# A change to a kernel

A Trainium2 kernel in Tile for eight cores. Each change is traced through the code before it is run; then its result is given, and at the end why.

## The inputs

From the reference program:

~~~python
D_MODEL = 1024
BATCH = 1
SEQ = 512
DEPTH = 1
SSM_EXPAND = 2
SSM_D_INNER = SSM_EXPAND * D_MODEL
SSM_HEAD_DIM = 64
SSM_N_HEADS = SSM_D_INNER // SSM_HEAD_DIM
SSM_N_GROUPS = 8
SSM_D_STATE = 128
SSM_CHUNK = 128
SSM_CONV_DIM = SSM_D_INNER + 2 * SSM_N_GROUPS * SSM_D_STATE
GDN_HEAD_K = 128
GDN_HEAD_V = 128
GDN_N_QK_HEADS = D_MODEL // GDN_HEAD_K
GDN_N_V_HEADS = 2 * GDN_N_QK_HEADS
GDN_KEY_DIM = GDN_N_QK_HEADS * GDN_HEAD_K
GDN_VAL_DIM = GDN_N_V_HEADS * GDN_HEAD_V
GDN_CHUNK = 64
GDN_CONV_DIM = 2 * GDN_KEY_DIM + GDN_VAL_DIM
CONV_K = 4
MLP_HIDDEN = 4 * D_MODEL
EPS = 1e-6
IN_SPLIT_SIZES = (SSM_D_INNER, SSM_CONV_DIM, SSM_N_HEADS, GDN_CONV_DIM, GDN_VAL_DIM,
                  GDN_N_V_HEADS, GDN_N_V_HEADS, D_MODEL, D_MODEL)
IN_PROJ_DIM = sum(IN_SPLIT_SIZES)
kernel_name = "hybrid_ssd_gdn_sandwich_adaln_block"
_first_inputs = setup_float32
_narrow_inputs = setup_float32
~~~

The reference program's inputs, by name, type and shape, before any split over the cores:

~~~text
x: bfloat16 [1, 512, 1024]
c: bfloat16 [1, 1024]
w_ada: bfloat16 [1, 1024, 6144]
b_ada: bfloat16 [1, 6144]
norm_mix_pre: bfloat16 [1, 1024]
norm_mix_post: bfloat16 [1, 1024]
w_in: bfloat16 [1, 1024, 14400]
ssm_conv_w: bfloat16 [1, 4, 4096]
ssm_conv_b: bfloat16 [1, 4096]
ssm_dt_bias: bfloat16 [1, 32]
ssm_A_log: bfloat16 [1, 32]
ssm_D: bfloat16 [1, 32]
ssm_norm_w: bfloat16 [1, 2048]
gdn_conv_w: bfloat16 [1, 4, 4096]
gdn_dt_bias: bfloat16 [1, 16]
gdn_A_log: bfloat16 [1, 16]
gdn_norm_w: bfloat16 [1, 128]
w_ssm_up: bfloat16 [1, 2048, 1024]
w_gdn_up: bfloat16 [1, 2048, 1024]
w_out: bfloat16 [1, 1024, 1024]
norm_mlp_pre: bfloat16 [1, 1024]
norm_mlp_post: bfloat16 [1, 1024]
w_mlp_up: bfloat16 [1, 1024, 4096]
w_mlp_down: bfloat16 [1, 4096, 1024]
~~~

## The kernel

This version passes the check below.

~~~python
import numpy as np
import ml_dtypes
import concourse.bass as bass
from concourse import mybir
BF = mybir.dt.bfloat16
F32 = mybir.dt.float32
U8 = mybir.dt.uint8
ACT = mybir.ActivationFunctionType
ALU = mybir.AluOpType
GROUPS = [list(range(8))]
EPS = 1e-6
S8 = ("core_a", "core_b", "hbm")
O_Z, O_X, O_B, O_C, O_DT = 0, 2048, 4096, 5120, 6144
O_Q, O_K, O_V, O_ZG, O_BG, O_AG, O_GS, O_GG = 6176, 7200, 8224, 10272, 12320, 12336, 12352, 13376
def input_shard_spec():
    return {
        "ssm_dt_bias": (None, S8), "ssm_A_log": (None, S8), "ssm_D": (None, S8),
        "gdn_dt_bias": (None, S8), "gdn_A_log": (None, S8), "ssm_norm_w": (None, S8),
        "w_mlp_up": (None, None, S8), "w_mlp_down": (None, S8, None),
    }
def _consts():
    i = np.arange(128)
    k, s = i[:, None], i[None, :]
    ident = (k == s)
    upper = (k <= s)
    lower = (k > s)
    ones = np.ones((128, 128))
    nstrict = -(k > s).astype(np.float32)
    em = np.zeros((128, 4, 2, 128))
    for r in range(8):
        for a in range(16):
            for t in range(4):
                for h in range(2):
                    em[r * 16 + a, t, h, h * 64 + t * 16 + a] = 1
    cb = np.concatenate([m.astype(np.float32) for m in (ident, upper, lower, ones, nstrict)] + [em.reshape(128, 1024)], 1)
    msk = np.zeros((128, 14, 128), np.uint8)
    for l in range(7):
        b = 1 << l
        m = ((k // b) % 2 == 1) & (s // b == k // b - 1)
        msk[:, 2 * l] = m
        msk[:, 2 * l + 1] = m.T
    pair = ((k % 64) == (s % 64)).astype(np.float32)
    half = np.zeros((128, 2, 128), np.float32)
    half[:, 0, :64] = 1
    half[:, 1, 64:] = 1
    cf = np.concatenate([ident.astype(np.float32), pair, half.reshape(128, 256)], 1).astype(np.float32)
    return cb.astype(ml_dtypes.bfloat16), msk.reshape(128, 14 * 128), cf
def kernel(tc, ins, outs):
    nc = tc.nc
    V, A, P, T = nc.vector, nc.scalar, nc.gpsimd, nc.tensor
    PW = nc.gpsimd
    out = outs[0]
    cb_np, msk_np, cf_np = _consts()
    cb_d = nc.inline_tensor(cb_np, name="cst_bf")
    mk_d = nc.inline_tensor(msk_np, name="cst_u8")
    cf_d = nc.inline_tensor(cf_np, name="cst_f32")
    pidg = nc.gpsimd.partition_id()
    with tc.sbuf_pool(name="ar", bufs=1) as AR, tc.sbuf_pool(name="w", bufs=1) as W, tc.sbuf_pool(name="sm", bufs=2) as SM, \
            tc.psum_pool(name="pa", bufs=3) as PA, tc.psum_pool(name="pb", bufs=3) as PB, tc.psum_pool(name="pc", bufs=2) as PC:
        S0 = 68 * 1024 + 256
        def at(off_kb, shape, dt, name):
            return AR.tile(shape, dt, name=name, offset=int(off_kb * 1024))
        def sat(off_kb, shape, dt, name):
            return AR.tile(shape, dt, name=name, offset=S0 + int(off_kb * 1024))
        def psa(dt=F32, n=512):
            return PA.tile([128, n], dt, name="psa", tag="psa")
        def psc(dt=F32, n=512):
            return PC.tile([128, n], dt, name="psc", tag="psc")
        def psb(dt=F32, n=512):
            return PB.tile([128, n], dt, name="psb", tag="psb")
        ctiny = W.tile([128, 8], F32, name="ctiny")
        V.memset(ctiny[:, 0:1], EPS)
        V.memset(ctiny[:, 1:2], 1.0)
        V.memset(ctiny[:, 2:6], -0.5)
        V.memset(ctiny[:, 6:7], EPS * EPS * 128)
        c_eps, c_one, c_mh, c_ee = ctiny[:, 0:1], ctiny[:, 1:2], ctiny[:, 2:6], ctiny[:, 6:7]
        xt = [at(12 + 2 * t, [128, 1024], BF, f"xt{t}") for t in range(4)]
        def x_load(t):
            nc.sync.dma_start(out=xt[t][:], in_=ins["x"][0, t * 128:(t + 1) * 128, :])
        cT = W.tile([128, 8], BF, name="cT")
        nc.sync.dma_start(out=cT[:], in_=ins["c"][0].rearrange("(k p) -> p k", p=128))
        x_load(0)
        pid = nc.sync.partition_id()
        wada = at(0, [128, 8, 3, 256], BF, "wada")
        bT = W.tile([128, 3, 2], BF, name="bT")
        mpre = W.tile([128, 8], BF, name="mpre")
        cb = W.tile([128, cb_np.shape[1]], BF, name="cb")
        pida = nc.scalar.partition_id()
        def ada_load(j):
            nc.sync.dma_start(out=wada[:, :, j, :],
                              in_=ins["w_ada"][0][:, bass.ds(pid * 256 + j * 2048, 256)].rearrange("(k p) c -> p k c", p=128))
        def bada_load(j):
            nc.scalar.dma_start(out=bT[:, j, :], in_=ins["b_ada"][0, bass.ds(pida * 256 + j * 2048, 256)].rearrange("(h p) -> p h", p=128))
        bada_load(0)
        A.preload_act_table_set("natural_log_exp_and_others")
        ada_load(0)
        x_load(1)
        nc.sync.dma_start(out=cb[:, 0:640], in_=cb_d[:, 0:640])
        x_load(2)
        x_load(3)
        nc.sync.dma_start(out=mpre[:], in_=ins["norm_mix_pre"][0].rearrange("(k p) -> p k", p=128))
        cf = W.tile([128, cf_np.shape[1]], F32, name="cf")
        ident, upper, lower, ones, nstrict = [cb[:, i * 128:(i + 1) * 128] for i in range(5)]
        em = cb[:, 640:1664].rearrange("p (i h m) -> p i h m", i=4, h=2)
        identf, pair = cf[:, 0:128], cf[:, 128:256]
        half = cf[:, 256:512].rearrange("p (h m) -> p h m", h=2)
        crow = W.tile([128, 128], BF, name="crow")
        rows = W.tile([128, 128], BF, name="rows")
        V.memset(crow[:], 0.0)
        P.memset(rows[:], 0.0)
        R_SCW, R_GCW, R_SCB = 0, 16, 32
        R_MPOST, R_LPRE, R_LPOST, R_SNW, R_GNW = 0, 8, 16, 24, 26
        scw, gcw = ins["ssm_conv_w"][0], ins["gdn_conv_w"][0]
        def two(src, n):
            return src.rearrange("t (b c) -> t b c", b=2)[:, :, bass.ds(pidg * n, n)]
        for r, n, src in (
                (R_GCW, 8, two(gcw[:, 0:2048], 128)),
                (R_GCW + 8, 8, gcw[:, bass.ds(pidg * 256 + 2048, 256)].rearrange("t (b c) -> t b c", b=2)),
                (R_SCW, 8, scw[:, bass.ds(pidg * 256, 256)].rearrange("t (b c) -> t b c", b=2)),
                (R_SCW + 8, 8, two(scw[:, 2048:4096], 128)),
                (R_SCB, 2, ins["ssm_conv_b"][0:1, bass.ds(pidg * 256, 256)].rearrange("o (a c) -> (o a) c", c=128)),
                (R_SCB + 2, 2, two(ins["ssm_conv_b"][0:1, 2048:4096], 128))):
            nc.gpsimd.dma_start(out=crow[r:r + n, :], in_=src)
        def conv_row(ti):
            return (R_SCW if ti < 4 else R_GCW) + ((ti % 4) // 2) * 8 + ti % 2
        vec = W.tile([128, 16], BF, name="vec")
        for off, n, nm in ((0, 2, "gdn_dt_bias"), (2, 4, "ssm_dt_bias"), (6, 2, "gdn_A_log"), (8, 4, "ssm_A_log")):
            nc.sync.dma_start(out=vec[:, off:off + n], in_=ins[nm][0:1, :].broadcast_to([128, n]))
        win = ins["w_in"][0]
        def wload(name, n, off, o):
            t = at(o, [128, 8, n], BF, name)
            nc.sync.dma_start(out=t[:], in_=win[:, bass.ds(pid * n + off, n)].rearrange("(k p) c -> p k c", p=128))
            return t
        wsm = at(20, [128, 8, 8], BF, "wsm")
        for o, n, off in ((0, 2, O_AG), (2, 4, O_DT), (6, 2, O_BG)):
            nc.sync.dma_start(out=wsm[:, :, o:o + n], in_=win[:, bass.ds(pid * n + off, n)].rearrange("(k p) c -> p k c", p=128))
        wk = wload("wk", 128, O_K, 20.25)
        wq = wload("wq", 128, O_Q, 22.25)
        wv = wload("wv", 256, O_V, 24.25)
        mk = W.tile([128, 14, 128], U8, name="mk")
        nc.sync.dma_start(out=mk[:], in_=mk_d[:, :].rearrange("p (a b) -> p a b", a=14))
        wB = wload("wB", 128, O_B, 28.25)
        wC = wload("wC", 128, O_C, 30.25)
        wx = wload("wx", 256, O_X, 32.25)
        nc.sync.dma_start(out=vec[:, 12:16], in_=ins["ssm_D"][0:1, :].broadcast_to([128, 4]))
        wz = wload("wz", 256, O_Z, 48)
        wzg = wload("wzg", 256, O_ZG, 52)
        ada_load(1)
        ada_load(2)
        wgs = wload("wgs", 128, O_GS, 56)
        wgg = wload("wgg", 128, O_GG, 58)
        nc.sync.dma_start(out=cb[:, 640:1664], in_=cb_d[:, 640:1664])
        nc.sync.dma_start(out=cf[:], in_=cf_d[:, :])
        xo = sat(22, [64, 1024], BF, "xo")
        nc.sync.dma_start(out=xo[:], in_=ins["x"][0, bass.ds(pid * 64, 64), :])
        for r, n, src in (
                (R_GNW, 1, ins["gdn_norm_w"][0:1, :]),
                (R_SNW, 2, ins["ssm_norm_w"][0].rearrange("(a c) -> a c", c=128)),
                (R_MPOST, 8, ins["norm_mix_post"][0].rearrange("(a c) -> a c", c=128)),
                (R_LPRE, 8, ins["norm_mlp_pre"][0].rearrange("(a c) -> a c", c=128)),
                (R_LPOST, 8, ins["norm_mlp_post"][0].rearrange("(a c) -> a c", c=128))):
            nc.sync.dma_start(out=rows[r:r + n, :], in_=src)
        wguB = W.tile([128, 8, 1024], BF, name="wguB")
        wguA = at(0, [128, 8, 1024], BF, "wguA")
        def wgu_load(t, q):
            for hf in range(2):
                nc.sync.dma_start(out=t[:, hf * 4:hf * 4 + 4, :], in_=ins["w_gdn_up"][0, q * 1024 + hf * 512:q * 1024 + hf * 512 + 512, :].rearrange("(k p) c -> p k c", p=128))
        wgu_load(wguB, 1)
        wguk = [wguA[:, k, :] for k in range(8)] + [wguB[:, k, :] for k in range(8)]
        def exchange(dst, src, stream=None, **kw):
            with tc.collective(replica_groups=GROUPS, shared_outs=[dst], sems=1, stream=stream) as cc:
                (recv,) = cc.sems
                inc = cc.remote_dma_broadcast_einops(dst, src, remote_sem=recv, **kw)
                cc.wait_inc(recv, inc, acquire=[dst])
        with tc.manual_schedule(engines={mybir.EngineType.PE, mybir.EngineType.Activation, mybir.EngineType.DVE, mybir.EngineType.Pool}):
            cs = SM.tile([128, 8], F32, name="cs")
            A.activation(cs[:], cT[:], ACT.Exp, scale=-1.0)
            V.tensor_scalar_add(cs[:], cs[:], 1.0)
            V.reciprocal(cs[:], cs[:])
            cact = SM.tile([128, 8], BF, name="cact")
            V.tensor_mul(cact[:], cs[:], cT[:])
            def mod_part(j0, n, name):
                ps = psb(F32, 8)
                for j in range(j0, j0 + n):
                    for hf in range(2):
                        c_ = (j - j0) * 2 + hf
                        for k in range(8):
                            T.matmul(ps[:, c_:c_ + 1], wada[:, k, j, hf * 128:hf * 128 + 128], cact[:, k:k + 1], start=k == 0, stop=k == 7)
                loc = W.tile([128, 2 * n], F32, name=name + "l")
                V.tensor_add(loc[:], ps[:, 0:2 * n], bT[:, j0:j0 + n, :].rearrange("p j h -> p (j h)"))
                full = W.tile([128, 8, 2 * n], F32, name=name)
                exchange(full[:], loc[:], repeat="R p f -> S p R f")
                return full
            hT = at(60, [128, 8, 512], BF, "hT")
            tps = [(psa if k < 2 else psc)(BF, 1024) for k in range(4)]
            xss = [SM.tile([128, 1], F32, name=f"ss{t}") for t in range(4)]
            xrs = [SM.tile([128, 1], F32, name=f"rs{t}") for t in range(4)]
            def x_sq(t):
                junk = sat(6 + 2 * t, [128, 1024], BF, f"junk{t}")
                if t % 2 == 0:
                    A.activation(junk[:], xt[t][:], ACT.Square, scale=1.0 / 32, accum_out=xss[t][:])
                else:
                    V.scalar_tensor_tensor(junk[:], xt[t][:], 1.0 / 1024, xt[t][:], ALU.mult, ALU.mult, accum_out=xss[t][:])
            def x_rs(t):
                A.activation(xrs[t][:], xss[t][:], ACT.Ln, bias=c_eps)
                A.activation(xrs[t][:], xrs[t][:], ACT.Exp, scale=-0.5)
            def x_tr(t):
                xn = sat(2 + 2 * (t % 2), [128, 1024], BF, f"xn{t}")
                V.tensor_scalar_mul(xn[:], xt[t][:], xrs[t][:])
                for k in range(8):
                    T.transpose(tps[k // 2][:, (k % 2) * 512 + t * 128:(k % 2) * 512 + t * 128 + 128], xn[:, k * 128:(k + 1) * 128], ident)
            modA = mod_part(0, 1, "modA")
            hps = psb()
            def heat(n):
                for _ in range(n):
                    T.matmul(hps[:], ident, cb[:, 0:512], start=True, stop=True)
            x_sq(0)
            x_rs(0)
            x_tr(0)
            heat(4)
            x_sq(1)
            x_rs(1)
            x_sq(2)
            x_tr(1)
            heat(1)
            x_sq(3)
            x_rs(2)
            x_tr(2)
            x_rs(3)
            x_tr(3)
            heat(3)
            def bc(ap, n):
                return ap.unsqueeze(1).broadcast_to([128, n, ap.shape[-1]])
            eA = SM.tile([128, 6], F32, name="eA")
            A.activation(eA[:], vec[:, 6:12], ACT.Exp)
            sh1 = W.tile([128, 8], F32, name="sh1")
            S1 = W.tile([128, 8], F32, name="S1")
            V.scalar_tensor_tensor(S1[:], modA[:, 4:8, :].rearrange("p r h -> p (r h)"), 1.0, mpre[:], ALU.add, ALU.mult)
            V.tensor_copy(sh1[:], modA[:, 0:4, :].rearrange("p r h -> p (r h)"))
            def evict(k, act):
                src = tps[k // 2][:, (k % 2) * 512:(k % 2) * 512 + 512]
                if act:
                    A.activation(hT[:, k, :], src, ACT.Identity, bias=sh1[:, k:k + 1], scale=S1[:, k:k + 1])
                else:
                    V.tensor_scalar(hT[:, k, :], src, S1[:, k:k + 1], sh1[:, k:k + 1], ALU.mult, ALU.add)
            for k in (0, 1, 4):
                evict(k, True)
            for k in (2, 3, 6, 7, 5):
                evict(k, False)
            cr_ps = psb(BF, 128)
            T.transpose(cr_ps[:], crow[:], ident)
            cprm = W.tile([128, 128], BF, name="cprm")
            V.tensor_copy(cprm[:], cr_ps[:])
            cpb = W.tile([128, 4], F32, name="cpb")
            V.tensor_copy(cpb[:], cr_ps[:, R_SCB:R_SCB + 4])
            dg = at(36.25, [128, 8, 4, 128], BF, "dg")
            def mk_dg(ti, eng):
                r = conv_row(ti)
                cw = cprm[:, r:r + 8].rearrange("p (j b) -> p j b", b=2)[:, :, 0:1].broadcast_to([128, 4, 128])
                eng.tensor_tensor(dg[:, ti], bc(ident, 4), cw, ALU.mult)
            mk_dg(5, V)
            mk_dg(4, V)
            TT = sat(14, [128, 4, 2, 128], BF, "TT")
            RR = sat(16, [128, 4, 2, 128], BF, "RR")
            for g in range(2):
                V.tensor_copy(TT[:, 2 * g:2 * g + 2].rearrange("p c h l -> p (c h) l"), bc(ident, 4))
                V.tensor_copy(RR[:, 2 * g:2 * g + 2].rearrange("p c h l -> p (c h) l"), bc(ident, 4))
            def proj(wt, off):
                ps = psa()
                for i, k in enumerate((0, 2, 3, 1, 6, 7, 4, 5)):
                    T.matmul(ps[:], wt[:, k, off:off + 128], hT[:, k, :], start=i == 0, stop=i == 7)
                return ps
            coff = {"kT": 18, "qT": 19, "vT0": 20, "vT1": 21, "kn": 22, "qn": 23, "BT": 28, "CT": 29, "xT0": 30, "xT1": 31}
            def conv_in(ps, ti):
                ci = SM.tile([128, 516], BF, name="ci", bufs=3)
                V.memset(ci[:, 0:4], 0.0)
                if ti >= 4:
                    V.tensor_copy(ci[:, 4:516], ps[:])
                else:
                    A.copy(ci[:, 4:516], ps[:])
                return ci
            def conv_mm(ci, ti, name):
                p2 = psa()
                for j in range(4):
                    T.matmul(p2[:], dg[:, ti, j, :], ci[:, j + 1:j + 513], start=j == 0, stop=j == 3)
                return p2
            def conv_out(p2, ti, name):
                o = sat(coff[name], [128, 512], BF, name)
                if ti < 4:
                    A.activation(o[:], p2[:], ACT.Silu, bias=cpb[:, ti:ti + 1])
                else:
                    A.activation(o[:], p2[:], ACT.Silu)
                return o
            def conv(wt, off, ti, name):
                return conv_out(conv_mm(conv_in(proj(wt, off), ti), ti, name), ti, name)
            pk = proj(wk, 0)
            sps = psb()
            for c in range(4):
                for k in range(8):
                    T.matmul(sps[:, c * 8:c * 8 + 8], hT[:, k, c * 128:(c + 1) * 128], wsm[:, k, :], start=k == 0, stop=k == 7)
            pq = proj(wq, 0)
            sv = sps[:, 0:32].rearrange("p (c e) -> p c e", e=8)
            raw = SM.tile([128, 4, 6], F32, name="raw")
            V.tensor_tensor(raw[:], sv[:, :, 0:6], bc(vec[:, 0:6], 4), ALU.add)
            ax = SM.tile([128, 4, 6], F32, name="ax")
            V.scalar_tensor_tensor(ax[:], raw[:], -1.0, raw[:], ALU.mult, ALU.max)
            A.activation(ax[:], ax[:], ACT.Exp, scale=-1.0)
            A.activation(ax[:], ax[:], ACT.Ln, bias=c_one)
            sp = W.tile([128, 4, 6], F32, name="sp")
            V.scalar_tensor_tensor(sp[:], raw[:], 0.0, ax[:], ALU.max, ALU.add)
            av = W.tile([128, 4, 6], F32, name="av")
            V.scalar_tensor_tensor(av[:], sp[:], -1.0, bc(eA[:], 4), ALU.mult, ALU.mult)
            beta = W.tile([128, 4, 2], F32, name="beta")
            A.activation(beta[:], sv[:, :, 6:8], ACT.Exp, scale=-1.0)
            V.tensor_scalar_add(beta[:], beta[:], 1.0)
            V.reciprocal(beta[:], beta[:])
            avb = W.tile([128, 24], BF, name="avb")
            V.tensor_copy(avb[:, 0:8].rearrange("p (c h) -> p c h", h=2), av[:, :, 0:2])
            V.tensor_copy(avb[:, 8:24].rearrange("p (c h) -> p c h", h=4), av[:, :, 2:6])
            wps = psb()
            T.matmul(wps[:, 0:24], lower, avb[:], start=True, stop=True)
            T.matmul(wps[:, 24:48], upper, avb[:], start=True, stop=True)
            wsE = W.tile([128, 48], F32, name="wsE")
            A.activation(wsE[:], wps[:, 0:48], ACT.Exp)
            wsG, wsS = wsE[:, 0:8].rearrange("p (c h) -> p c h", h=2), wsE[:, 8:24].rearrange("p (c h) -> p c h", h=4)
            ecG = wsE[:, 24:32].rearrange("p (c h) -> p c h", h=2)
            ck = conv_in(pk, 5)
            DTg = sat(40, [128, 4, 2, 128], BF, "DTg")
            EBg = sat(42, [128, 4, 2, 128], BF, "EBg")
            DTs = sat(44, [128, 4, 4, 128], BF, "DTs")
            EBs = sat(48, [128, 4, 4, 128], BF, "EBs")
            DN = sat(0, [128, 4, 2, 128], BF, "DN")
            def masked(eng, t, mask, lo):
                eng.tensor_tensor(t[:], bc(mask, 8), avb[:, lo:lo + 8].unsqueeze(2).broadcast_to([128, 8, 128]), ALU.mult)
                return t
            def decay(dst, st, src, q, pool=psb):
                d = pool()
                T.matmul(d[:], st, src[:, q * 4:q * 4 + 4, :].rearrange("p a l -> p (a l)"), start=True, stop=True)
                A.activation(dst, d[:], ACT.Exp)
            fl = lambda t, c, n: t[:, c:c + n].rearrange("p c h l -> p (c h l)")
            aU = masked(V, sat(32, [128, 8, 128], BF, "aU"), upper, 0)
            aL = masked(P, sat(34, [128, 8, 128], BF, "aL"), lower, 0)
            mk_dg(6, P)
            mk_dg(7, P)
            p2k = conv_mm(ck, 5, "kT")
            cq = conv_in(pq, 4)
            p2q = conv_mm(cq, 4, "qT")
            pv0 = proj(wv, 0)
            kT = conv_out(p2k, 5, "kT")
            qT = conv_out(p2q, 4, "qT")
            def tok_sumsq(src, name):
                sq = SM.tile([128, 512], BF, name="sq")
                V.tensor_mul(sq[:], src[:], src[:])
                ps = psb(F32, 4)
                for c in range(4):
                    T.matmul(ps[:, c:c + 1], sq[:, c * 128:(c + 1) * 128], ones[:, 0:1], start=True, stop=True)
                o = W.tile([128, 4], F32, name=name)
                V.tensor_scalar_add(o[:], ps[:], EPS)
                return o
            ksq = tok_sumsq(kT, "ksq")
            rk2 = W.tile([128, 4], F32, name="rk2")
            V.reciprocal(rk2[:], ksq[:])
            rk1 = W.tile([128, 4], F32, name="rk1")
            P.tensor_tensor(rk1[:], ksq[:], c_mh, ALU.pow)
            def e2(ap):
                return ap.unsqueeze(2).broadcast_to([128, 4, 2])
            bk2 = W.tile([128, 4, 2], F32, name="bk2")
            V.tensor_tensor(bk2[:], beta[:], e2(rk2[:]), ALU.mult)
            NA = sat(2, [128, 4, 2, 128], BF, "NA")
            AT = sat(4, [128, 4, 2, 128], BF, "AT")
            QE = sat(6, [128, 4, 2, 128], BF, "QE")
            VB = sat(8, [128, 4, 2, 128], BF, "VB")
            KBE = sat(10, [128, 4, 2, 128], BF, "KBE")
            KD = sat(12, [128, 4, 2, 128], BF, "KD")
            def b2(ap, n=2):
                return ap.unsqueeze(1).broadcast_to([128, n, 128])
            def dmm(st, src, q, pool):
                d = pool()
                T.matmul(d[:], st, src[:, q * 4:q * 4 + 4, :].rearrange("p a l -> p (a l)"), start=True, stop=True)
                return d
            dN = [dmm(upper, aL, q, psb) for q in range(2)]
            for q in range(2):
                A.activation(fl(DN, 2 * q, 2), dN[q][:], ACT.Exp)
            kk = psc()
            for c in range(4):
                T.matmul(kk[:, c * 128:(c + 1) * 128], kT[:, c * 128:(c + 1) * 128], kT[:, c * 128:(c + 1) * 128], start=True, stop=True)
            kkm = SM.tile([128, 4, 128], BF, name="kkm", bufs=1)
            V.tensor_tensor(kkm[:], kk[:].rearrange("p (c l) -> p c l", c=4), bc(nstrict, 4), ALU.mult)
            for c in range(4):
                for h in range(2):
                    V.scalar_tensor_tensor(NA[:, c, h, :], DN[:, c, h, :], bk2[:, c, h:h + 1], kkm[:, c, :], ALU.mult, ALU.mult)
            qk = psc()
            for c in range(4):
                T.matmul(qk[:, c * 128:(c + 1) * 128], kT[:, c * 128:(c + 1) * 128], qT[:, c * 128:(c + 1) * 128], start=True, stop=True)
            for q in range(2):
                decay(fl(DTg, 2 * q, 2), lower, aU, q)
            for q in range(2):
                decay(fl(EBg, 2 * q, 2), ones, aU, q)
            qkm = sat(36, [128, 4, 128], BF, "qkm")
            V.tensor_tensor(qkm[:], qk[:].rearrange("p (c l) -> p c l", c=4), bc(upper, 4), ALU.mult)
            be2 = W.tile([128, 4, 2], F32, name="be2")
            P.tensor_tensor(be2[:], bk2[:], ecG, ALU.mult)
            bv = W.tile([128, 4, 2], F32, name="bv")
            P.tensor_tensor(bv[:], beta[:], e2(rk1[:]), ALU.mult)
            Dc = W.tile([128, 2], F32, name="Dc")
            for i in range(2):
                for hh in range(2):
                    P.tensor_copy(Dc[hh * 64:hh * 64 + 64, i:i + 1], vec[hh * 64:hh * 64 + 64, 12 + 2 * i + hh:13 + 2 * i + hh])
        aUs = [masked(P, sat(28 + 2 * i, [128, 8, 128], BF, f"aUs{i}"), upper, 8 + 8 * i) for i in range(2)]
        for ti in (2, 3, 0, 1):
            mk_dg(ti, P)
        for j in (1, 2):
            bada_load(j)
        modB = mod_part(1, 2, "modB")
        wgu_load(wguA, 0)
        wup = W.tile([128, 8, 512], BF, name="wup")
        nc.sync.dma_start(out=wup[:], in_=ins["w_mlp_up"][0].rearrange("(k p) c -> p k c", p=128))
        prob = lambda t, g: t[:, 2 * g:2 * g + 2].rearrange("p c h l -> p (c h) l")
        for l in range(7):
            for g in range(2):
                n_, t_, r_ = prob(NA, g), prob(TT, g), prob(RR, g)
                p1 = psb()
                p1v = p1[:].rearrange("p (a l) -> p a l", a=4)
                if l == 0:
                    V.copy_predicated(t_, b2(mk[:, 0, :], 4), n_)
                    for q in range(4):
                        T.matmul(p1v[:, q, :], n_[:, q, :], ident, start=True, stop=True)
                    V.copy_predicated(r_, b2(mk[:, 1, :], 4), p1v)
                    continue
                for q in range(4):
                    T.matmul(p1v[:, q, :], n_[:, q, :], r_[:, q, :], start=True, stop=True)
                pp = SM.tile([128, 4, 128], BF, name="pp")
                A.activation(pp[:], p1v, ACT.Copy)
                p2 = psb()
                p2v = p2[:].rearrange("p (a l) -> p a l", a=4)
                for q in range(4):
                    T.matmul(p2v[:, q, :], t_[:, q, :], pp[:, q, :], start=True, stop=True)
                if l < 6:
                    p3 = psb()
                    p3v = p3[:].rearrange("p (a l) -> p a l", a=4)
                    for q in range(4):
                        T.matmul(p3v[:, q, :], pp[:, q, :], t_[:, q, :], start=True, stop=True)
                V.copy_predicated(r_, b2(mk[:, 2 * l + 1, :], 4), p2v)
                if l < 6:
                    V.copy_predicated(t_, b2(mk[:, 2 * l, :], 4), p3v)
        qsq = tok_sumsq(qT, "qsq")
        V.tensor_scalar_mul(qsq[:], qsq[:], EPS * 128)
        with tc.manual_schedule(engines={mybir.EngineType.Activation}):
            for c in range(4):
                decay(fl(DTs, c, 1), lower, aUs[c // 2], c % 2, psc)
                decay(fl(EBs, c, 1), ones, aUs[c // 2], c % 2, psc)
            pv1 = proj(wv, 128)
            vT = [conv_out(conv_mm(conv_in(pv0, 6), 6, "vT0"), 6, "vT0")]
            vT.append(conv_out(conv_mm(conv_in(pv1, 7), 7, "vT1"), 7, "vT1"))
        for c in range(4):
            sl = slice(c * 128, (c + 1) * 128)
            V.tensor_tensor(AT[:, c], DTg[:, c], b2(qkm[:, c, :]), ALU.mult)
            tp = psc(BF, 384)
            T.transpose(tp[:, 0:128], kT[:, sl], ident)
            T.transpose(tp[:, 128:256], vT[0][:, sl], ident)
            T.transpose(tp[:, 256:384], vT[1][:, sl], ident)
            for h in range(2):
                if c > 0:
                    A.activation(KBE[:, c, h, :], tp[:, 0:128], ACT.Copy, scale=be2[:, c, h:h + 1])
                if c < 3:
                    A.activation(KD[:, c, h, :], tp[:, 0:128], ACT.Copy, scale=wsG[:, c, h:h + 1])
                A.activation(VB[:, c, h, :], tp[:, 128 + h * 128:256 + h * 128], ACT.Copy, scale=bv[:, c, h:h + 1])
        for c in range(1, 4):
            P.tensor_tensor(QE[:, c], EBg[:, c], b2(qT[:, c * 128:(c + 1) * 128]), ALU.mult)
        ST = [[W.tile([128, 128], BF, name=f"ST{h}_{i}") for i in range(2)] for h in range(2)]
        oT = [sat(24 + h, [128, 512], BF, f"oT{h}") for h in range(2)]
        for c in range(4):
            for h in range(2):
                if c > 0:
                    wp = psb(F32, 128)
                    T.matmul(wp[:], KBE[:, c, h, :], RR[:, c, h, :], start=True, stop=True)
                    wT = SM.tile([128, 128], BF, name="wT")
                    A.mul(wT[:], wp[:], -1.0)
                vp = psb(F32, 128)
                T.matmul(vp[:], RR[:, c, h, :], VB[:, c, h, :], start=True, stop=c == 0)
                if c > 0:
                    T.matmul(vp[:], wT[:], ST[h][c % 2][:], start=False, stop=True)
                vn = SM.tile([128, 128], BF, name="vn")
                V.tensor_copy(vn[:], vp[:])
                op = psb(F32, 128)
                if c > 0:
                    T.matmul(op[:], ST[h][c % 2][:], QE[:, c, h, :], start=True, stop=False)
                T.matmul(op[:], vn[:], AT[:, c, h, :], start=c == 0, stop=True)
                A.copy(oT[h][:, c * 128:(c + 1) * 128], op[:])
                if c < 3:
                    sp_ = psb(F32, 128)
                    T.matmul(sp_[:], KD[:, c, h, :], vn[:], start=True, stop=True)
                    nxt = ST[h][(c + 1) % 2]
                    if c == 0:
                        V.tensor_copy(nxt[:], sp_[:])
                    else:
                        V.scalar_tensor_tensor(nxt[:], ST[h][c % 2][:], EBg[:, c, h, 127:128], sp_[:], ALU.mult, ALU.add)
        pr_ps = psb(BF, 128)
        T.transpose(pr_ps[:], rows[:], ident)
        prm = W.tile([128, 128], F32, name="prm")
        V.tensor_copy(prm[:], pr_ps[:])
        BT = conv(wB, 0, 2, "BT")
        CT = conv(wC, 0, 3, "CT")
        xT = [conv(wx, 128 * i, i, f"xT{i}") for i in range(2)]
        yT = [sat(34 + i, [128, 512], BF, f"yT{i}") for i in range(2)]
        Sst = [W.tile([128, 4, 64], BF, name=f"Sst{i}") for i in range(2)]
        def ssd_chunk(c):
            sl = slice(c * 128, (c + 1) * 128)
            cps = psc(F32, 128)
            T.matmul(cps[:], BT[:, sl], CT[:, sl], start=True, stop=True)
            cbm = SM.tile([128, 128], BF, name="cbm")
            V.tensor_mul(cbm[:], cps[:], upper)
            MM = SM.tile([128, 4, 128], BF, name="MM")
            V.tensor_tensor(MM[:], DTs[:, c], b2(cbm[:], 4), ALU.mult)
            tp = psc(BF, 384)
            T.transpose(tp[:, 0:128], xT[0][:, sl], ident)
            T.transpose(tp[:, 128:256], xT[1][:, sl], ident)
            T.transpose(tp[:, 256:384], BT[:, sl], ident)
            xd = SM.tile([128, 4, 64], BF, name="xd")
            V.tensor_tensor(xd[:], tp[:, 0:256].rearrange("p (h q) -> p h q", h=4),
                            sp[:, c, 2:6].unsqueeze(2).broadcast_to([128, 4, 64]), ALU.mult)
            if c < 3:
                xw = SM.tile([128, 4, 64], BF, name="xw")
                V.tensor_tensor(xw[:], xd[:], wsS[:, c, :].unsqueeze(2).broadcast_to([128, 4, 64]), ALU.mult)
                Bs = SM.tile([128, 128], BF, name="Bs")
                A.copy(Bs[:], tp[:, 256:384])
            if c > 0:
                CE = SM.tile([128, 4, 128], BF, name="CE")
                P.tensor_tensor(CE[:], EBs[:, c], b2(CT[:, sl], 4), ALU.mult)
            for i in range(2):
                yp = psc(F32, 128)
                for hh in range(2):
                    h = 2 * i + hh
                    o = yp[hh * 64:hh * 64 + 64, :]
                    T.matmul(o, xd[:, h, :], MM[:, h, :], start=True, stop=c == 0)
                    if c > 0:
                        T.matmul(o, Sst[c % 2][:, h, :], CE[:, h, :], start=False, stop=True)
                V.scalar_tensor_tensor(yT[i][:, sl], xT[i][:, sl], Dc[:, i:i + 1], yp[:], ALU.mult, ALU.add)
            if c < 3:
                sps_ = psc(F32, 256)
                T.matmul(sps_[:], Bs[:], xw[:].rearrange("p h q -> p (h q)"), start=True, stop=True)
                nxt = Sst[(c + 1) % 2]
                pv = sps_[:].rearrange("p (h q) -> p h q", h=4)
                if c == 0:
                    A.copy(nxt[:], pv)
                else:
                    V.tensor_tensor(nxt[:], Sst[c % 2][:], EBs[:, c, :, 127:128].broadcast_to([128, 4, 64]), ALU.mult)
                    V.tensor_tensor(nxt[:], nxt[:], pv, ALU.add)
        def silu_proj(wt, dst, o):
            for i in range(2):
                ps = proj(wt, 128 * i)
                t = sat(o + i, [128, 512], BF, f"{dst}{i}")
                A.activation(t[:], ps[:], ACT.Silu)
                yield t
        gy = W.tile([128, 8, 4, 64], BF, name="gy")
        ygs = gy[:, :, 0:2, :]
        gyd = W.tile([128, 8, 4, 64], BF, name="gyd")
        ygd, gdst = gyd[:, :, 0:2, :], gyd[:, :, 2:4, :]
        v8 = lambda ap: ap.rearrange("p (s t) -> p s t", s=8)
        ssd_chunk(0)
        zg = list(silu_proj(wzg, "zg", 26))
        zws, gsq = [], []
        for h in range(2):
            zw = SM.tile([128, 512], BF, name="zw")
            V.tensor_scalar_mul(zw[:], zg[h][:], prm[:, R_GNW:R_GNW + 1])
            V.tensor_mul(zw[:], zw[:], oT[h][:])
            zws.append(zw)
            sq = SM.tile([128, 512], BF, name="sq")
            V.tensor_mul(sq[:], oT[h][:], oT[h][:])
            gsq.append(sq)
        ssd_chunk(1)
        for h in range(2):
            ps = psb(F32, 4)
            for c in range(4):
                T.matmul(ps[:, c:c + 1], gsq[h][:, c * 128:(c + 1) * 128], ones[:, 0:1], start=True, stop=True)
            t = SM.tile([128, 4], F32, name="nt")
            V.scalar_tensor_tensor(t[:], ps[:], 1.0 / 128, qsq[:], ALU.mult, ALU.add)
            P.tensor_tensor(t[:], t[:], c_mh, ALU.pow)
            rb = psb()
            for c in range(4):
                dd = SM.tile([128, 128], BF, name="dd")
                A.mul(dd[:], ident, t[:, c:c + 1])
                T.matmul(rb[:, c * 128:(c + 1) * 128], ones, dd[:], start=True, stop=True)
            V.tensor_tensor(ygs[:, :, h, :], v8(zws[h][:]), v8(rb[:]), ALU.mult)
        ssd_chunk(2)
        ssd_chunk(3)
        for i, w_ in enumerate((wgs, wgg)):
            ps = proj(w_, 0)
            th = sat(38 + i, [128, 512], BF, f"th{i}")
            A.activation(th[:], ps[:], ACT.Tanh, scale=0.5)
            V.tensor_scalar(gy[:, :, 2 + i, :], th[:].rearrange("p (s t) -> p s t", s=8), 0.5, 0.5, ALU.mult, ALU.add)
        exchange(gyd[:].rearrange("p r a t -> p r (a t)"), gy[:].rearrange("p r a t -> p r (a t)"), stream="g", rearrange="R p S f -> S p R f")
        def col_rstd(parts, scale, bias, o, name):
            ps = psb()
            for i, p_ in enumerate(parts):
                T.matmul(ps[:], ones, p_, start=i == 0, stop=i == len(parts) - 1)
            A.activation(ps[:], ps[:], ACT.Ln, bias=bias, scale=scale)
            rb = sat(o, [128, 512], BF, name)
            A.activation(rb[:], ps[:], ACT.Exp, scale=-0.5)
            return rb
        with tc.manual_schedule(engines={mybir.EngineType.Activation}):
            zs = list(silu_proj(wz, "zs", 32))
            A.preload_act_table_set("natural_log_exp_and_others")
        wsuq = [at(16 + 8 * q, [128, 4, 1024], BF, f"wsu{q}") for q in range(4)]
        wo = sat(0, [128, 8, 1024], BF, "wo")
        for hf in range(2):
            nc.sync.dma_start(out=wo[:, hf * 4:hf * 4 + 4, :], in_=ins["w_out"][0, hf * 512:hf * 512 + 512, :].rearrange("(k p) c -> p k c", p=128))
        def wsu_load(q):
            nc.sync.dma_start(out=wsuq[q][:], in_=ins["w_ssm_up"][0, q * 512:(q + 1) * 512, :].rearrange("(k p) c -> p k c", p=128))
        wsuk = [wsuq[k // 4][:, k % 4, :] for k in range(16)]
        wsu_load(0)
        wsu_load(1)
        wsu_load(2)
        wsu_load(3)
        v42 = lambda ap: ap.rearrange("p (r h) -> p r h", h=2)
        G1 = W.tile([128, 8], F32, name="G1")
        V.tensor_tensor(v42(G1[:]), modB[:, 0:4, 0:2], v42(prm[:, R_MPOST:R_MPOST + 8]), ALU.mult)
        sh2 = W.tile([128, 8], F32, name="sh2")
        V.tensor_copy(v42(sh2[:]), modB[:, 4:8, 0:2])
        S2 = W.tile([128, 8], F32, name="S2")
        V.scalar_tensor_tensor(v42(S2[:]), modB[:, 0:4, 2:4], 1.0, v42(prm[:, R_LPRE:R_LPRE + 8]), ALU.add, ALU.mult)
        G2 = W.tile([128, 8], F32, name="G2")
        V.tensor_tensor(v42(G2[:]), modB[:, 4:8, 2:4], v42(prm[:, R_LPOST:R_LPOST + 8]), ALU.mult)
        yss = W.tile([128, 8, 2, 64], BF, name="yss")
        yz = []
        sqs = []
        for i in range(2):
            t = sat(36 + i, [128, 512], BF, f"yz{i}")
            V.tensor_mul(t[:], yT[i][:], zs[i][:])
            yz.append(t)
            s = sat(38 + i, [128, 512], BF, f"ysq{i}")
            V.tensor_mul(s[:], t[:], t[:])
            sqs.append(s)
        for i in range(2):
            V.tensor_scalar_mul(yz[i][:], yz[i][:], prm[:, R_SNW + i:R_SNW + i + 1])
        rb = col_rstd([s[:] for s in sqs], 1.0 / 256, c_eps, 44, "srb")
        for i in range(2):
            V.tensor_tensor(yss[:, :, i, :], v8(yz[i][:]), v8(rb[:]), ALU.mult)
        ysd = W.tile([128, 8, 2, 64], BF, name="ysd")
        exchange(ysd[:].rearrange("p r a t -> p r (a t)"), yss[:].rearrange("p r a t -> p r (a t)"), stream="s", rearrange="R p S f -> S p R f")
        def upproj(wt, src):
            ps = psa()
            for d in range(8):
                for k in range(16):
                    T.matmul(ps[:, d * 64:(d + 1) * 64], wt[k][:, d * 128:(d + 1) * 128], src[:, k // 2, k % 2, :], start=k == 0, stop=k == 15)
            return ps
        xoT = W.tile([128, 8, 64], F32, name="xoT")
        xp = psa(BF, 512)
        for k in range(8):
            T.transpose(xp[:, k * 64:(k + 1) * 64], xo[:, k * 128:(k + 1) * 128], ident[0:64, 0:64])
        A.copy(xoT[:].rearrange("p k t -> p (k t)"), xp[:])
        def up_half(wt, src, q):
            ps = psa(F32, 256)
            for d in range(4):
                for k in range(16):
                    T.matmul(ps[:, d * 64:(d + 1) * 64], wt[k][:, (4 * q + d) * 128:(4 * q + d + 1) * 128], src[:, k // 2, k % 2, :], start=k == 0, stop=k == 15)
            return ps[:].rearrange("p (d t) -> p d t", d=4)
        mg = at(64, [128, 8, 64], F32, "mg")
        ms = at(66, [128, 8, 64], F32, "ms")
        mT = W.tile([128, 8, 64], BF, name="mT")
        qs = [slice(4 * q, 4 * q + 4) for q in range(2)]
        for q in range(2):
            V.tensor_tensor(mg[:, qs[q]], up_half(wguk, ygd, q), gdst[:, qs[q], 1, :], ALU.mult)
        for q in range(2):
            V.tensor_tensor(ms[:, qs[q]], up_half(wsuk, ysd, q), gdst[:, qs[q], 0, :], ALU.mult)
            V.tensor_add(mT[:, qs[q]], mg[:, qs[q]], ms[:, qs[q]])
        opv = []
        for q in range(2):
            ps = psa(F32, 256)
            for d in range(4):
                for k in range(8):
                    T.matmul(ps[:, d * 64:(d + 1) * 64], wo[:, k, (4 * q + d) * 128:(4 * q + d + 1) * 128], mT[:, k, :], start=k == 0, stop=k == 7)
            opv.append(ps[:].rearrange("p (d t) -> p d t", d=4))
        wdn = at(16, [128, 4, 1024], BF, "wdn")
        nc.sync.dma_start(out=wdn[:], in_=ins["w_mlp_down"][0].rearrange("(k p) c -> p k c", p=128))
        b64 = lambda ap: ap.unsqueeze(2).broadcast_to([128, 4, 64])
        bt4 = lambda ap: ap.unsqueeze(1).broadcast_to([128, 4, 64])
        def rms64(sqv, dt, name):
            ps = psb(F32, 64)
            for k in range(8):
                T.matmul(ps[:], ones, sqv[:, k, :], start=k == 0, stop=k == 7)
            A.activation(ps[:], ps[:], ACT.Ln, bias=c_eps, scale=1.0 / 1024)
            r = SM.tile([128, 64], dt, name=name)
            A.activation(r[:], ps[:], ACT.Exp, scale=-0.5)
            return r
        sq1 = SM.tile([128, 8, 64], BF, name="sq1")
        og = SM.tile([128, 8, 64], F32, name="og", bufs=1)
        for q in range(2):
            A.activation(sq1[:, qs[q]], opv[q], ACT.Square)
            V.tensor_tensor(og[:, qs[q]], opv[q], b64(G1[:, qs[q]]), ALU.mult)
        r1 = rms64(sq1, F32, "r1")
        x1 = W.tile([128, 8, 64], F32, name="x1")
        sq2 = SM.tile([128, 8, 64], BF, name="sq1")
        for q in range(2):
            V.tensor_tensor(og[:, qs[q]], og[:, qs[q]], bt4(r1[:]), ALU.mult)
            V.tensor_add(x1[:, qs[q]], og[:, qs[q]], xoT[:, qs[q]])
            A.activation(sq2[:, qs[q]], x1[:, qs[q]], ACT.Square)
        xs2 = SM.tile([128, 8, 64], F32, name="og", bufs=1)
        for q in range(2):
            V.tensor_tensor(xs2[:, qs[q]], x1[:, qs[q]], b64(S2[:, qs[q]]), ALU.mult)
        r2 = rms64(sq2, F32, "r1")
        h2 = W.tile([128, 8, 64], BF, name="h2")
        h2a = [sat(16 + 4 * q, [128, 8, 4, 64], BF, f"h2a{q}") for q in range(2)]
        for q in range(2):
            ks = slice(4 * q, 4 * q + 4)
            V.tensor_tensor(xs2[:, ks], xs2[:, ks], r2[:].unsqueeze(1).broadcast_to([128, 4, 64]), ALU.mult)
            V.tensor_tensor(h2[:, ks], xs2[:, ks], sh2[:, ks].unsqueeze(2).broadcast_to([128, 4, 64]), ALU.add)
            exchange(h2a[q][:].rearrange("p r k t -> p r (k t)"), h2[:, ks].rearrange("p k t -> p (k t)"), stream="gs"[q], repeat="R p f -> S p R f")
        dgk = sat(40, [128, 8, 128], F32, "dgk")
        P.tensor_tensor(dgk[:], bc(identf, 8), G2[:].unsqueeze(2).broadcast_to([128, 8, 128]), ALU.mult)
        g2p = psa()
        for k in range(4):
            for hh in range(2):
                T.matmul(g2p[:, k * 128:(k + 1) * 128], half[:, hh, :], dgk[:, hh * 4 + k, :], start=hh == 0, stop=hh == 1)
        g2r = W.tile([128, 512], F32, name="g2r")
        A.copy(g2r[:], g2p[:])
        hps = psb()
        for _ in range(4):
            T.matmul(hps[:], h2[:, 0:2, :].rearrange("p k t -> p (k t)"), wdn[:, 0, 0:512], start=True, stop=True)
        hid = [sat(48 + m, [128, 512], BF, f"hid{m}") for m in range(4)]
        ups = [psa(), psa(), psa(), psb()]
        for q in range(2):
            for m in range(4):
                for k in range(4):
                    T.matmul(ups[m][:], wup[:, 4 * q + k, m * 128:(m + 1) * 128], h2a[q][:, :, k, :], start=q + k == 0, stop=q + k == 4)
        for m in range(4):
            ps = ups[m]
            rl = SM.tile([128, 512], BF, name="sq")
            A.activation(rl[:].rearrange("p (i s a) -> p s i a", i=4, s=8), ps[:].rearrange("p (s i a) -> p s i a", s=8, i=4), ACT.Relu)
            V.tensor_mul(hid[m][:], rl[:], rl[:])
        x1p = psb()
        for k in range(4):
            for hh in range(2):
                T.matmul(x1p[hh * 64:hh * 64 + 64, k * 128:(k + 1) * 128], x1[:, hh * 4 + k, :], identf, start=True, stop=True)
        x1r = W.tile([128, 512], F32, name="x1r")
        A.copy(x1r[:], x1p[:])
        dsrc = sat(24, [128, 4, 1024], BF, "dsrc")
        ddst = [sat(32 + 4 * q, [128, 2, 1024], BF, f"ddst{q}") for q in range(2)]
        fp = psb()
        for i in range(4):
            for n in range(2):
                ps = psa()
                for m in range(4):
                    lt = hid[m][:, i * 128:(i + 1) * 128]
                    T.matmul(ps[:], lt, wdn[:, m, n * 512:(n + 1) * 512], start=m == 0, stop=m == 3)
                if n == 0:
                    A.copy(dsrc[:, i, 0:512], ps[:])
                else:
                    V.tensor_copy(dsrc[:, i, 512:1024], ps[:])
            if i % 2:
                exchange(ddst[i // 2][:].rearrange("p i d -> p (i d)"), dsrc[:, i - 1:i + 1, :].rearrange("p i d -> p (i d)"), stream="gs"[i // 2], rearrange="R (S a) f -> S (R a) f")
        hp2 = psb()
        for _ in range(9):
            T.matmul(hp2[:], dsrc[:, 3, 896:1024], wdn[:, 0, 0:512], start=True, stop=True)
        for i in range(4):
            for hh in range(2):
                T.matmul(fp[:], em[:, i, hh, :], ddst[i // 2][:, i % 2, hh * 512:(hh + 1) * 512], start=i + hh == 0, stop=i + hh == 4)
        junk2 = SM.tile([128, 512], BF, name="sq")
        fs = SM.tile([128, 1], F32, name="fs")
        A.activation(junk2[:], fp[:], ACT.Square, accum_out=fs[:])
        fg = SM.tile([128, 8, 64], F32, name="og", bufs=1)[:].rearrange("p a b -> p (a b)")
        V.tensor_tensor(fg, fp[:], g2r[:], ALU.mult)
        f2 = psb(F32, 1)
        T.matmul(f2[:], pair, fs[:], start=True, stop=True)
        fr = SM.tile([128, 1], F32, name="fr")
        A.activation(fr[:], f2[:], ACT.Ln, bias=c_eps, scale=1.0 / 1024)
        A.activation(fr[:], fr[:], ACT.Exp, scale=-0.5)
        fo = W.tile([128, 512], BF, name="fo")
        fa = [sat(40 + 4 * q, [128, 8, 256], BF, f"fa{q}") for q in range(2)]
        ov = out[0].rearrange("(r t) (h f) -> h t r f", r=8, h=2)
        for q in range(2):
            cs_ = slice(256 * q, 256 * q + 256)
            V.scalar_tensor_tensor(fo[:, cs_], fg[:, cs_], fr[:], x1r[:, cs_], ALU.mult, ALU.add)
            exchange(fa[q][:], fo[:, cs_], stream="gs"[q], repeat="R p f -> S p R f")
        for q in range(2):
            cs_ = slice(256 * q, 256 * q + 256)
            nc.sync.dma_start(out=ov[0][:, :, cs_], in_=fa[q][0:64])
            nc.scalar.dma_start(out=ov[1][:, :, cs_], in_=fa[q][64:128])
~~~

## The check

Each version is built for the chip and then run in the instruction-level simulator with its race detector on. The run must end, and the outputs must be finite and agree with the reference within bounds. A version can fail by a data race, a semaphore race, a deadlock, NaN or inf, wrong values, a read of memory that it has not written, or a refusal by the build. The simulator fills memory that was never written with NaN and refuses most reads of bytes that still belong to an earlier tile. Tile gives a tile its slot at its first write; tiles of one tag take their slots in the order in which the code first writes them, while other ready work may be reordered; a deadlock over slots is found when the kernel is built.

## Change 1, to the kernel above

~~~diff
--- before.py
+++ after.py
@@ -2,6 +2,7 @@
 import ml_dtypes
 import concourse.bass as bass
 from concourse import mybir
+from concourse.libnrt import PhysicalAddress, get_dma_mask_from_physical
 BF = mybir.dt.bfloat16
 F32 = mybir.dt.float32
 U8 = mybir.dt.uint8
@@ -766,13 +767,23 @@
         A.activation(fr[:], f2[:], ACT.Ln, bias=c_eps, scale=1.0 / 1024)
         A.activation(fr[:], fr[:], ACT.Exp, scale=-0.5)
         fo = W.tile([128, 512], BF, name="fo")
-        fa = [sat(40 + 4 * q, [128, 8, 256], BF, f"fa{q}") for q in range(2)]
+        V.scalar_tensor_tensor(fo[:], fg, fr[:], x1r[:], ALU.mult, ALU.add)
+        fa = sat(40, [128, 8, 512], BF, "fa")
+        phys_of = {PhysicalAddress.from_phys(k).to_logical(): k for k in range(128)}
+        with tc.collective(replica_groups=GROUPS, shared_outs=[fa[:]], sems=1, stream="g") as cc:
+            (recv,) = cc.sems
+            for arm in tc.SwitchCoreId([mybir.EngineType.Pool], n=128):
+                base = arm.logical - arm.logical % 8
+                root = phys_of[base]
+                if arm.logical == base:
+                    inc = sum(bin(get_dma_mask_from_physical(phys_of[base + r], root)).count("1") for r in range(1, 8))
+                    cc.wait_entry_barrier(synchronizes=[fa[:]])
+                    cc.wait_inc(recv, inc, acquire=[fa[:]])
+                else:
+                    to = PhysicalAddress.from_phys(root)
+                    cc.remote_dma(fa[:, arm.logical % 8, :], fo[:], remote_sem=recv, pid=to.pnc, routing_id=to.rid,
+                                  dma_engine_mask=get_dma_mask_from_physical(arm.pa.phys, root))
         ov = out[0].rearrange("(r t) (h f) -> h t r f", r=8, h=2)
-        for q in range(2):
-            cs_ = slice(256 * q, 256 * q + 256)
-            V.scalar_tensor_tensor(fo[:, cs_], fg[:, cs_], fr[:], x1r[:, cs_], ALU.mult, ALU.add)
-            exchange(fa[q][:], fo[:, cs_], stream="gs"[q], repeat="R p f -> S p R f")
-        for q in range(2):
-            cs_ = slice(256 * q, 256 * q + 256)
-            nc.sync.dma_start(out=ov[0][:, :, cs_], in_=fa[q][0:64])
-            nc.scalar.dma_start(out=ov[1][:, :, cs_], in_=fa[q][64:128])
+        for h, eng in ((0, nc.sync), (1, nc.scalar)):
+            eng.dma_start(out=ov[h][:, 0], in_=fo[h * 64:h * 64 + 64, :])
+            eng.dma_start(out=ov[h][:, 1:8], in_=fa[h * 64:h * 64 + 64, 1:8, :])
~~~

### Trace

1. The diff, in order.
   - Import hunk: adds `PhysicalAddress` and `get_dma_mask_from_physical`. No buffer is touched.
   - `fa`: two tiles `[128, 8, 256]` at 40 and 44 become one `sat(40, [128, 8, 512], BF, "fa")`.
   - `fo`: two half-width `scalar_tensor_tensor` instructions become one over 512 columns.
   - Exchange: two broadcasts on streams g and s become one collective on stream "g" with one semaphore `recv`, and a Pool switch over 128 core ids. The root arm waits and the other arms send.
   - Stores: four DMAs from `fa[q]` become two from `fo` into `ov[h][:, 0]` and two from `fa[:, 1:8]` into `ov[h][:, 1:8]`.

2. Space. One row of `fa` is 8 x 512 x 2 = 8192 bytes, so it covers 40 to 48 KiB past `S0`. The two old tiles were 4096 bytes each at 40 and 44, the same span. `hid` starts at 48 and `ddst[1]` ends at 40, so neither is overlapped. `dgk` is 8 x 128 x 4 = 4096 bytes at 40 to 44 and was already under the old `fa[0]`. The footprint is unchanged.

3. The `fo` instruction. `fg` is `[128, 512]` F32 in SBUF, `fr` is a `[128, 1]` scalar, `x1r` is `[128, 512]` F32, and the output is BF in SBUF. All start at partition 0, so the start quadrants agree. `fr` is written by the two activations just above. The operands are legal, and one instruction gives the same numbers as the two halves.

4. Is the mathematics of the gather right on the root? Take base 0. On logical core 1, `arm.logical % 8` is 1 and `fo` goes to `fa[:, 1, :]` of the root. Core 4 writes slot 4 and core 7 writes slot 7. Slot 0 stays empty, and the root takes its own rows from `fo`. Each source row is 512 x 2 = 1024 bytes, and so is each destination row. The slots are disjoint, so the seven writes do not collide.

5. Is the wait amount on the root right? `inc` is the sum, for r = 1 to 7, of the set bits of `get_dma_mask_from_physical(phys_of[base + r], root)`. The senders use `get_dma_mask_from_physical(arm.pa.phys, root)`. With `arm.pa.phys` the physical id of logical base + r, the arguments are the same seven pairs. The Trainium skill states that each participating engine's last descriptor posts +1, which makes a count of set bits plausible. Whether `cc.remote_dma` fills its increment up to 16 is not printed, so the amount remains unconfirmed rather than shown wrong.

6. May a sender write before the root has finished with the old bytes? The root calls `cc.wait_entry_barrier(synchronizes=[fa[:]])`. The senders make no such call by name. The passing `exchange` made none either, so the barrier for a sending call lies inside the library, which is not shown. The prior users of 40 to 48 on the root are `dgk`, read by the `g2p` matmuls, and much older tiles such as `DTg`. The barrier names `fa`, which is the right region. No unordered write follows from the printed lines.

7. Shapes of the stores. `ov` is `h t r f`, so `ov[h]` is `[64, 8, 512]`. `ov[h][:, 0]` is `[64, 512]`, matching `fo[h * 64:h * 64 + 64, :]`. `ov[h][:, 1:8]` is `[64, 7, 512]`, matching `fa[h * 64:h * 64 + 64, 1:8, :]`. Sync and Activation both issue plain copies without a cast as before. The build has no visible ground for refusal here.

8. What does the root read? `fo` is local, and slots 1 to 7 are filled remotely and acquired by `wait_inc(recv, inc, acquire=[fa[:]])`. Row block 0 of the output holds tokens 0 to 63, which are core 0's own tokens by `xo`'s `pid * 64`. The root's output is complete.

9. What do cores 1 to 7 read? The store loop `for h, eng in ((0, nc.sync), (1, nc.scalar))` stands outside the switch, so it runs on every core. On core 3 the arm taken is the `else` arm. Its only transfer has `pid=to.pnc, routing_id=to.rid` of the root, so its bytes land in core 0's SBUF. The question is who writes `fa[:, 1:8, :]` on core 3.
   - Core 3's own switch arm writes only remotely.
   - Cores 1, 2 and 4 to 7 also address the root.
   - Core 0 takes the root arm, which sends nothing.
   
   The removed `exchange(fa[q][:], ..., repeat="R p f -> S p R f")` was the line that gave every core all eight slots, and its `wait_inc` ran on every core. Nothing replaces it on cores 1 to 7.

10. What lies in those bytes on core 3? `fa` is 40 to 48 KiB past `S0`. Bytes 40 to 44 were last written as `dgk`. Bytes 44 to 48 held `DTs` and, at 44, `srb`. So `eng.dma_start(out=ov[h][:, 1:8], in_=fa[...])` on core 3 reads bytes that an earlier tile left, under a tile name that no write on that core has reached. That is the read the simulator refuses. Declaring `shared_outs=[fa[:]]` gives Tile a producer for scheduling, so the build need not object, but it puts no bytes there.

11. Independently, on core 3 `ov[h][:, 0]` receives core 3's own `fo`, which is tokens 192 to 255, in the rows for tokens 0 to 63. A comparison of that core's output would find wrong values. Whether outputs other than the root's are compared is not printed; the read in step 10 does not depend on that.

12. Could cores 1 to 7 hang? They have no `recv` wait, and the root's wait is fed by all seven senders. `fo` is read by both the send and the local store; both only read it. No cycle is visible.

13. Weighing. The root's path holds up apart from the unseen increment convention of step 5. On seven cores the final stores read slots 1 to 7 of `fa`, which no line fills there; this holds on every schedule. Wrong rows in those cores' outputs come after that read. The forecast is a refused read of stale bytes. The remaining chance of passing rests on the simulator treating the shared output as written on all cores and on only the root's output being compared.

Verdict before the run: it reads memory that it has not written, or goes out of bounds (chance of passing: 32 in 100).

### Result

The version read memory that it had not written, or went out of bounds.

~~~text
concourse.bass_interp.WorkerFailure: Worker process crashed during simulation: 2 (exit code 1), 3 (exit code 1), 4 (exit code 1), 5 (exit code 1), 6 (exit code 1), 7 (exit code 1), 8 (exit code 1)
Worker 2 raised RuntimeError: Attempt to read data for sbuf tensor fa_1990 (id: 247) accessed memory that's potentially conflicting with
- DTs_418 (line 65, id: 74)
- srb_1405 (line 65, id: 211)
- dgk_1819 (line 65, 
~~~

## Trying a fix

Steps 9 and 10 found this fault. Worker 2 stops reading `fa_1990` over `DTs_418`, `srb_1405` and `dgk_1819`; the message is cut there. Workers 2 to 8 crash, matching the seven senders. The stores of gathered rows belong on the root alone.

~~~diff
--- before.py
+++ after.py
@@ -785,5 +785,7 @@
                                   dma_engine_mask=get_dma_mask_from_physical(arm.pa.phys, root))
         ov = out[0].rearrange("(r t) (h f) -> h t r f", r=8, h=2)
-        for h, eng in ((0, nc.sync), (1, nc.scalar)):
-            eng.dma_start(out=ov[h][:, 0], in_=fo[h * 64:h * 64 + 64, :])
-            eng.dma_start(out=ov[h][:, 1:8], in_=fa[h * 64:h * 64 + 64, 1:8, :])
+        for arm in tc.SwitchCoreId([mybir.EngineType.Pool], n=128):
+            if arm.logical % 8 == 0:
+                for h in range(2):
+                    nc.gpsimd.dma_start(out=ov[h][:, 0], in_=fo[h * 64:h * 64 + 64, :])
+                    nc.gpsimd.dma_start(out=ov[h][:, 1:8], in_=fa[h * 64:h * 64 + 64, 1:8, :])
~~~

Only the root now reads `fa`, after the first switch has joined and `recv` has reached its count. The seven senders read `fo` and never local `fa`. Footprint is unchanged. Risks are the unconfirmed amount `inc`, hidden until now by the crashes, empty arms or DMAs in a Pool switch, and a comparison of the senders' outputs, which stay unwritten. The last risk weighs most. Chance of passing: 57 in 100.

The patched version passed the check.

The run confirms that the stores on the seven senders were the fault and that `inc` and the empty arms hold in the simulator; the patched version was not run on a chip. The patch cures the fault. It gives up the sync and Activation issue of the stores, now all on Pool, and leaves the senders' `out` unwritten, which the check evidently accepts. The root arm of the first switch might hold the stores too, which is untested.

## Why change 1 failed

The rule, from the check's description, is that the simulator refuses most reads of bytes that still belong to an earlier tile. The changed code sends only to the root, and such a push writes nothing into `fa` on the sending cores. Before the change, the broadcast with `repeat="R p f -> S p R f"` filled both `fa` tiles on every core, so stores outside any arm were safe.

On a chip (not run) the read would return leftover bytes and harm only the non-root cores' own outputs. The passing run indicates that those are not compared, so the root's result would stand.

The trace in hindsight. Step 9 decided it, by following the `else` arm on core 3 and finding no writer of `fa[:, 1:8, :]`; step 10 named the old tiles.

Step 12 is false in "They have no `recv` wait": the join pads the other arms up to the largest announced count, so a dependent after it waits for that count there too. No hang follows, as the step concludes. Step 9's "its `wait_inc` ran on every core" is also inexact: `cc.wait_inc` executes nothing by default and only declares the count, and later accesses to the acquired buffer wait for it.

Step 10's remark on `shared_outs` and the build was a guess; the run shows only that the build accepted it. Steps 5 and 6 left the increment and the senders' barrier to unseen library lines. The patched version keeps those lines and `phys_of` as they were, so the simulator accepts them in that form. Step 11 left open whether other outputs are compared: in the patched version the senders store nothing to `out`, so theirs evidently are not. Its wrong rows are gone with the stores.

To carry over. When an all-to-all exchange becomes a gather to one core, check every read of the gathered buffer that stands outside the per-core arms: on each non-root core some line must still write those bytes first, or the read must not run there.
